# A change to a kernel

A Trainium2 kernel in Tile. Each change is traced through the code before it is run; then its result is given, and at the end why.

## The inputs

From the reference program:

~~~python
D_MODEL = 2048
BATCH = 1
SEQ = 256
DEPTH = 1
ATT_WIDTH = D_MODEL // 2
ATT_HEAD_DIM = 64
ATT_HEADS = ATT_WIDTH // ATT_HEAD_DIM
ATT_KV_HEADS = 4
ATT_KV_WIDTH = ATT_KV_HEADS * ATT_HEAD_DIM
WINDOW = 128
ATT_BLOCK = 128
ML_WIDTH = D_MODEL // 2
ML_HEADS = 4
ML_HEAD_DIM = ML_WIDTH // ML_HEADS
ML_CHUNK = 64
CONV_WIDTH = 4
F_BIAS_LO = 3.0
F_BIAS_HI = 6.0
N_BRANCHES = 2
PEER_HEADS = 8
N_KEYS = 128
N_EXPERTS = N_KEYS * N_KEYS
PEER_KEY_DIM = 128
PEER_TOPK_HALF = 16
PEER_TOPK = 16
PEER_TOKEN_BLOCK = 128
EPS = 1e-6
NEG_INF = -1e30
IN_SIZES = (ATT_WIDTH, ATT_KV_WIDTH, ATT_KV_WIDTH,
            ML_WIDTH, ML_WIDTH, ML_WIDTH, ML_WIDTH, ML_HEADS, ML_HEADS,
            N_BRANCHES * D_MODEL)
IN_WIDTH = sum(IN_SIZES)
F_OFFSET = ATT_WIDTH + 2 * ATT_KV_WIDTH + 4 * ML_WIDTH + ML_HEADS
kernel_name = "hybrid_swa_mlstm_peer_block"
_drawn_inputs = setup_inputs
def setup_inputs(seed: int = 0) -> dict:
    key = jax.random.key(seed)
    ks = jax.random.split(key, 20)
    f32 = jnp.float32
    def nrm(k, shape, scale):
        return jax.random.normal(k, shape, f32) * scale
    Dp = DEPTH
    b_in = nrm(ks[3], (Dp, IN_WIDTH), 0.02)
    b_in = b_in.at[:, F_OFFSET:F_OFFSET + ML_HEADS].add(jnp.linspace(F_BIAS_LO, F_BIAS_HI, ML_HEADS))
    return {
        "x": nrm(ks[0], (BATCH, SEQ, D_MODEL), 1.0),
        "norm_mix_g": 1.0 + nrm(ks[1], (Dp, D_MODEL), 0.02),
        "w_in": nrm(ks[2], (Dp, D_MODEL, IN_WIDTH), D_MODEL ** -0.5),
        "b_in": b_in,
        "conv_w": nrm(ks[4], (Dp, CONV_WIDTH, 2 * ML_WIDTH), CONV_WIDTH ** -0.5),
        "conv_b": nrm(ks[5], (Dp, 2 * ML_WIDTH), 0.02),
        "q_norm_g": 1.0 + nrm(ks[6], (Dp, ATT_HEAD_DIM), 0.02),
        "k_norm_g": 1.0 + nrm(ks[7], (Dp, ATT_HEAD_DIM), 0.02),
        "sinks": nrm(ks[8], (Dp, ATT_HEADS), 0.5),
        "ml_norm_g": 1.0 + nrm(ks[9], (Dp, ML_WIDTH), 0.02),
        "w_proj_att": nrm(ks[10], (Dp, ATT_WIDTH, D_MODEL), ATT_WIDTH ** -0.5),
        "w_proj_ml": nrm(ks[11], (Dp, ML_WIDTH, D_MODEL), ML_WIDTH ** -0.5),
        "w_out": nrm(ks[12], (Dp, D_MODEL, D_MODEL), D_MODEL ** -0.5),
        "norm_ffn_g": 1.0 + nrm(ks[13], (Dp, D_MODEL), 0.02),
        "w_peer_q": nrm(ks[14], (Dp, D_MODEL, PEER_HEADS * 2 * PEER_KEY_DIM), D_MODEL ** -0.5),
        "peer_keys": nrm(ks[15], (Dp, PEER_HEADS, 2, N_KEYS, PEER_KEY_DIM), PEER_KEY_DIM ** -0.5),
        "peer_u": nrm(ks[16], (Dp, N_EXPERTS, D_MODEL), D_MODEL ** -0.5),
        "peer_v": nrm(ks[17], (Dp, N_EXPERTS, D_MODEL), PEER_HEADS ** -0.5),
    }
def setup_inputs(seed=0):
    import zlib
    import numpy as np
    out = dict(_drawn_inputs(seed))
    spreads = {}
    factors = {'norm_mix_g': 2.693,
     'conv_b': 36.402,
     'q_norm_g': 6.733,
     'k_norm_g': 6.597,
     'sinks': 143.628,
     'ml_norm_g': 15.082,
     'norm_ffn_g': 13.741}
    for name, (base, spread) in spreads.items():
        noise = np.random.default_rng([zlib.crc32(name.encode()), seed]).standard_normal(out[name].shape)
        drawn = base * np.exp(spread * noise) if base else spread * noise
        out[name] = __import__('jax').numpy.asarray(drawn.astype(out[name].dtype))
    for name, factor in factors.items():
        out[name] = (out[name] * factor).astype(out[name].dtype)
    return out
~~~

## The kernel

This version passes the check below. Parts that the changes do not touch are left out, as marked.

~~~python
from contextlib import ExitStack
import concourse.bass as bass
import concourse.tile as tile
from concourse import mybir
from concourse._compat import with_exitstack
from concourse.masks import make_identity
F32 = mybir.dt.float32
F32R = mybir.dt.float32r
U32 = mybir.dt.uint32
I32 = mybir.dt.int32
AF = mybir.ActivationFunctionType
OP = mybir.AluOpType
AX = mybir.AxisListType
PSUM = bass.MemoryType.PSUM
DRAM = bass.MemoryType.DRAM
P = 128
T = 256
NT = T // P
D = 2048
KT = D // P
AH, AKV, DH = 16, 4, 64
MH, MD = 4, 256
PH, NK, TOPK = 8, 128, 16
NE = NK
EPS = 1e-6
NEG = -1e30
LOW = -3.0e38
HU = 1024
QU = 512
SP = 32
ND = T - SP
PARTS = P // SP
HD = D // PARTS
@with_exitstack
def hybrid_block_kernel(ctx: ExitStack, tc: tile.TileContext, a, out):
    nc = tc.nc
    V, S, G, PE = nc.vector, nc.scalar, nc.gpsimd, nc.tensor
    cst = ctx.enter_context(tc.tile_pool(name="cst", bufs=1))
    strm = ctx.enter_context(tc.tile_pool(name="strm", bufs=4))
    xx = ctx.enter_context(tc.tile_pool(name="xx", bufs=1))
    dram = ctx.enter_context(tc.tile_pool(name="dram", bufs=1, space=DRAM))
    pmm = ctx.enter_context(tc.tile_pool(name="pmm", bufs=4, space=PSUM))
    psd = ctx.enter_context(tc.tile_pool(name="psd", bufs=4, space=PSUM))
    def pool(stack, name, bufs=1):
        return stack.enter_context(tc.tile_pool(name=name, bufs=bufs, reuse_waits="tile"))
    S.preload_act_table_set("natural_log_exp_and_others")
    ident = cst.tile([P, P], F32, name="ident")
    make_identity(nc, ident)
    ones = cst.tile([P, P], F32, name="ones")
    V.memset(ones, 1.0)
    rb = cst.tile([P, T], F32, name="rb")
    rcol = cst.tile([P, NT], F32, name="rcol")
    gcol = cst.tile([P, 2 * KT], F32, name="gcol")
    nc.sync.dma_start(gcol, a["gcol"])
    def rows(src, n):
        return bass.AP(tensor=src.tensor, offset=src.offset, ap=[[0, P], [1, n]])
    def rsqrt_(dst, src, tmp, n):
        V.tensor_scalar(src, src, 1.0 / n, EPS, op0=OP.mult, op1=OP.add)
        S.activation(dst, src, AF.Ln)
        S.activation(dst, dst, AF.Exp, scale=-0.5)
        V.tensor_mul(tmp, dst, dst)
        V.tensor_mul(tmp, tmp, src)
        V.tensor_scalar(tmp, tmp, -0.5, 1.5, op0=OP.mult, op1=OP.add)
        V.tensor_mul(dst, dst, tmp)
    def sigm(dst, src, nbias=0.0):
        S.activation(dst, src, AF.Exp, scale=-1.0, bias=nbias)
        V.tensor_scalar(dst, dst, 1.0, 1e38, op0=OP.add, op1=OP.min)
        sh = list(dst.shape)
        r = wk.tile(sh, F32, name=f"sr{sh[1]}", bufs=2)
        S.activation(r, dst, AF.Ln)
        S.activation(r, r, AF.Exp, scale=-1.0)
        V.tensor_mul(dst, dst, r)
        V.scalar_tensor_tensor(dst, dst, 2.0, r, op0=OP.subtract, op1=OP.mult, reverse0=True)
    def split(hi, lo, src):
        S.activation(hi, src, AF.Copy)
        V.tensor_sub(lo, src, hi.bitcast(F32))
    def load(src):
        raw = strm.tile([P, HU], F32, name="raw")
        nc.sync.dma_start(raw, src)
        return raw
    def parts_of(raw):
        hi = strm.tile([P, HU], F32R, name="hi", bufs=2)
        lo = strm.tile([P, HU], F32R, name="lo", bufs=2)
        split(hi, lo, raw)
        return hi, lo
    side, later, rows_todo = [], [], []
    pace = [0.0, 0.0]
    row_rate = [0.0]
    def tick():
        f = side.pop(0)
        if callable(f):
            f()
        elif next(f, f) is None:
            side.insert(min(1, len(side)), f)
    def flush():
        while later:
            later.pop(0)()
    def drain():
        flush()
        while side:
            tick()
    def step(parts, consume, rate):
        now = later[:]
        later.clear()
        consume(parts)
        for f in now:
            f()
        pace[0] = min(pace[0] + rate, 4.0)
        while pace[0] >= 1.0 and side:
            pace[0] -= 1.0
            tick()
        if rows_todo:
            pace[1] += row_rate[0]
            if pace[1] >= 1.0:
                pace[1] -= 1.0
                rows_todo.pop(0)()
    def run(units, rate=1.0):
        ready = None
        for u in units:
            nxt = (parts_of(load(u[0])), u[1])
            if ready:
                step(*ready, rate)
            ready = nxt
        if ready:
            step(*ready, rate)
    def ws_units(src, X, evac, kts=KT):
        st = {}
        per = HU // P
        def consume(h):
            def f(parts):
                if h == 0:
                    st["ps"] = pmm.tile([P, QU], F32, name="mm")
                ps = st["ps"]
                hi, lo = parts
                for j in range(per):
                    k = h * per + j
                    w = slice(j * P, (j + 1) * P)
                    PE.matmul(ps, hi[:, w], X[:, k].rearrange("p s t -> p (s t)"), start=(k == 0), stop=False)
                for j in range(per):
                    k = h * per + j
                    w = slice(j * P, (j + 1) * P)
                    PE.matmul(ps[:, :T], lo[:, w], X[:, k, 0], start=False, stop=(k == kts - 1))
                if h == kts // per - 1:
                    evac(ps)
            return f
        return [(src[:, h * HU:(h + 1) * HU], consume(h)) for h in range(kts // per)]
    def wm_units(src, X, evac, pre):
# ... lines 148 to 150 left out
        def consume(h):
            def f(parts):
                if h == 0:
                    st["ps"] = [pmm.tile([P, QU], F32, name="mm") for _ in range(NT)]
                    pre()
                hi, lo = [[part[:, q * QU:(q + 1) * QU] for q in range(per)] for part in parts]
                todo = [(q, t) for q in range(per) for t in range(NT)]
                for q, t in todo:
                    k = h * per + q
                    ts = slice(t * P, (t + 1) * P)
                    PE.matmul(st["ps"][t], xh[:, k, ts], hi[q], start=(k == 0), stop=False)
                    PE.matmul(st["ps"][t], xl[:, k, ts], hi[q], start=False, stop=False)
                for q, t in todo:
                    k = h * per + q
                    ts = slice(t * P, (t + 1) * P)
                    PE.matmul(st["ps"][t], xh[:, k, ts], lo[q], start=False, stop=(k == KT - 1))
                if h == KT // per - 1:
                    for t in range(NT):
                        evac(t, st["ps"][t])
            return f
        return [(src[:, h * HU:(h + 1) * HU], consume(h)) for h in range(KT // per)]
    def total(dst, a_, b_):
        S.activation(dst, b_, AF.Copy)
        V.tensor_add(dst, a_, dst)
    def finish_norm(acc):
        ps = psd.tile([P, QU], F32, name="sd")
        PE.matmul(ps[:, :T], ones, acc, start=True, stop=True)
        nv = wk.tile([P, T], F32, name="nv", tag="b1", bufs=NB["b1"])
        nsc = wk.tile([P, T], F32, name="nsc", tag="b1", bufs=NB["b1"])
        S.activation(nv, ps[:, :T], AF.Copy)
        rsqrt_(rb, nv, nsc, D)
        pc = psd.tile([P, QU], F32, name="sd")
        for t in range(NT):
            PE.transpose(pc[:, t * P:(t + 1) * P], rb[:, t * P:(t + 1) * P], ident)
        V.tensor_copy(rcol, pc[:, 0:T:P])
    x1d = dram.tile([T, D], F32, name="x1d")
    xgd = dram.tile([P, KT, ND], F32, name="xgd")
    exd = dram.tile([SP, PH * TOPK], F32, name="exd")
    X = xx.tile([P, KT, 2, T], F32R, name="X")
    mixer = ExitStack()
    mg = pool(mixer, "mg", 1)
    acol = mg.tile([P, 2 * KT * 6 + 2 * KT], F32, name="acol")
# ... lines 193 to 198 left out
    at = mg.tile([P, KT // 2, 2, T], F32R, name="at")
    mlx = mg.tile([P, KT // 2, 2, T], F32R, name="mlx")
    sqa = mg.tile([P, T], F32, name="sqa")
    wk = pool(mixer, "wk", 2)
    NB = {"b4": 4, "b2": 3, "b1": 6}
    mixs = ExitStack()
    mix = pool(mixs, "mix", 1)
    nbg = mg.tile([P, 2 * KT], F32, name="nbg")
    def load_x(c):
        xt = wk.tile([P, 4, T], F32, name="xt", tag="b4", bufs=NB["b4"])
        nc.sync.dma_start(xt, a["xT"][:, c * 4:(c + 1) * 4])
        return xt
    def norm_x(c):
        xt = xts[c]
        for j in range(4):
            k = c * 4 + j
            sq = wk.tile([P, T], F32, name="sq", tag="b1", bufs=NB["b1"])
# ... lines 216 to 223 left out
            xg = wk.tile([P, T], F32, name="xg", tag="b1", bufs=NB["b1"])
            V.tensor_scalar(xg, xt[:, j], gcol[:, k:k + 1], None, op0=OP.mult)
            split(X[:, k, 0], X[:, k, 1], xg)
    bgt = mix.tile([2 * MH, 1], F32, name="bgt")
    diff = mix.tile([P, P], F32, name="diff")
    tri = mix.tile([P, P], F32, name="tri")
    mskT = mix.tile([P, P], F32, name="mskT")
    msk = mix.tile([P, 2, P], F32, name="msk")
    sel = mix.tile([MH, MH, P], F32, name="sel")
    snk = mix.tile([P, AH], F32, name="snk")
    def mixer_consts():
        nc.sync.dma_start(bgt, a["bgt"])
        G.iota(diff, pattern=[[1, P]], base=0, channel_multiplier=-1, allow_small_or_imprecise_dtypes=True)
        V.tensor_scalar(tri, diff, 0.0, None, op0=OP.is_ge)
        V.tensor_scalar(mskT, diff, 0.0, NEG, op0=OP.is_lt, op1=OP.mult)
        V.tensor_scalar(msk[:, 0], diff, 0.0, NEG, op0=OP.is_le, op1=OP.mult)
        V.tensor_scalar(msk[:, 1], diff, 0.0, NEG, op0=OP.is_gt, op1=OP.mult)
        V.tensor_copy(sel, ident[:MH, :MH].unsqueeze(2).to_broadcast([MH, MH, P]))
        nc.sync.dma_start(snk, rows(a["sinks"], AH))
    gt = mix.tile([P, NT, 2 * MH], F32, name="gt")
    cc = mix.tile([P, 3, MH], F32, name="cc")
    em = mix.tile([P, NT, MH], F32, name="em")
    mr = [mix.tile([MH, 3, P], F32, name=f"mr{i}") for i in range(2)]
    mrow = mr[1]
    def evac_if(ps):
        rows_ = mix.tile([2 * MH, T], F32, name="ifr")
# ... lines 250 to 252 left out
        S.activation(rows_, rows_, AF.Identity, bias=bgt)
        def turn_gates():
            gps = psd.tile([P, QU], F32, name="sd")
            for t in range(NT):
                PE.transpose(gps[:, t * 8:t * 8 + 8], rows_[:, t * P:(t + 1) * P], ident[:2 * MH, :2 * MH])
            V.tensor_copy(gt, gps[:, 0:16].rearrange("p (t g) -> p t g", g=8))
            side.append(gate_chain())
        later.append(turn_gates)
    def gate_chain():
        fg = gt[:, :, 4:8]
        ig = gt[:, :, 0:4]
        lf = mix.tile([P, NT, MH], F32, name="lf")
        lft = mix.tile([P, NT, MH], F32, name="lft")
        V.tensor_scalar(lft, fg, -1.0, None, op0=OP.mult)
        V.tensor_max(lft, lft, fg)
        S.activation(lft, lft, AF.Exp, scale=-1.0)
        S.activation(lft, lft, AF.Ln, bias=1.0)
        V.tensor_scalar(lf, fg, 0.0, None, op0=OP.min)
        V.tensor_sub(lf, lf, lft)
        yield
        bps = psd.tile([P, QU], F32, name="sd")
# ... lines 274 to 276 left out
        bt = mix.tile([P, NT, MH], F32, name="bt")
# ... lines 278 to 281 left out
        cps = psd.tile([P, QU], F32, name="sd")
# ... lines 283 to 286 left out
        r0 = mix.tile([MH, 1], F32, name="r0")
# ... lines 288 to 299 left out
        mps = psd.tile([P, QU], F32, name="sd")
# ... lines 301 to 304 left out
        S.activation(em, em, AF.Exp, scale=-1.0)
    zqk = mix.tile([P, KT, T + 3], F32, name="zqk")
    G.memset(zqk[:, :, 0:3], 0.0)
    mqk = zqk[:, :, 3:]
    def conv(n):
        z = zqk[:, n]
        ac = wk.tile([P, T], F32, name="ac", tag="b1", bufs=NB["b1"])
        S.activation(ac, z[:, 0:T], AF.Identity, bias=cb[:, n:n + 1], scale=cw[:, n, 0:1])
        for j in range(1, 4):
            V.scalar_tensor_tensor(ac, z[:, j:j + T], cw[:, n, j:j + 1], ac, op0=OP.mult, op1=OP.add)
        e = wk.tile([P, T], F32, name="e", tag="b1", bufs=NB["b1"])
        sigm(e, ac)
        V.tensor_mul(mqk[:, n], ac, e)
    def evac_conv(n):
        def f(ps):
            total(mqk[:, n], ps[:, :T], ps[:, T:])
            V.tensor_mul(mqk[:, n], mqk[:, n], rb)
            later.append(lambda: S.activation(mqk[:, n], mqk[:, n], AF.Identity, bias=bz[:, n:n + 1]))
            side.append(lambda: conv(n))
        return f
# ... lines 325 to 347 left out
    units = []
# ... lines 349 to 353 left out
    aqk = mix.tile([P, NT, 1280], F32, name="aqk", tag="aqk")
    av = mix.tile([P, NT, 256], F32, name="av")
    v1 = mix.tile([P, NT, MH, MD + 1], F32, name="v1")
    V.memset(v1[:, :, :, MD:MD + 1], 1.0)
    bt_cur = {}
    def pre_bias(b):
        def f():
            t = wk.tile([P, QU], F32, name="bb")
            nc.sync.dma_start(t, rows(a["bm"][b:b + 1], QU))
            bt_cur[b] = t
        return f
    def evac_wm(b):
        def f(t, ps):
            bb = bt_cur[b]
            def stt(dst, sl):
                V.scalar_tensor_tensor(dst, ps[:, sl] if len(dst.shape) == 2 else
                                       ps[:, sl].rearrange("p (h d) -> p h d", d=MD),
                                       rcol[:, t:t + 1],
                                       bb[:, sl] if len(dst.shape) == 2 else
                                       bb[:, sl].rearrange("p (h d) -> p h d", d=MD),
                                       op0=OP.mult, op1=OP.add)
            if b < 2:
                stt(aqk[:, t, b * QU:(b + 1) * QU], slice(0, QU))
            elif b == 2:
                stt(aqk[:, t, 1024:1280], slice(0, 256))
                stt(av[:, t], slice(256, 512))
            elif b < 5:
                stt(v1[:, t, (b - 3) * 2:(b - 3) * 2 + 2, 0:MD], slice(0, QU))
            else:
                stt(mo[:, t, (b - 5) * QU:(b - 4) * QU], slice(0, QU))
        return f
    units = []
# ... lines 386 to 388 left out
    NQ = AH + AKV
    ss = mix.tile([P, NT, NQ], F32, name="ss")
    sst = mix.tile([P, NT, NQ], F32, name="sst")
    rq = mix.tile([P, NT, NQ], F32, name="rq")
    for t in range(NT):
        for g in range(5):
            sqt = wk.tile([P, 4, DH], F32, name="sq", tag="b1", bufs=NB["b1"])
# ... lines 396 to 399 left out
    qkT = mg.tile([P, AH // 2 + AKV, T], F32, name="qkT", tag="gA")
    qT = qkT[:, 0:AH // 2]
    kT = qkT[:, AH // 2:]
    for t in range(NT):
        ts = slice(t * P, (t + 1) * P)
        for g in range(4):
            src = aqk[:, t, g * 256:(g + 1) * 256].rearrange("p (h d) -> p h d", d=DH)
            V.tensor_mul(src, src, rq[:, t, g * 4:(g + 1) * 4].unsqueeze(2).to_broadcast([P, 4, DH]))
            ps = psd.tile([P, QU], F32, name="sd")
# ... lines 409 to 412 left out
        kd = wk.tile([P, AKV, 2, DH], F32, name="kd", tag="b2", bufs=NB["b2"])
# ... lines 414 to 416 left out
        ps = psd.tile([P, QU], F32, name="sd")
# ... lines 418 to 420 left out
    def attend(t, g):
# ... lines 422 to 424 left out
        s2 = wk.tile([P, 4, T], F32, name="s2", tag="b4", bufs=NB["b4"])
        for hp in range(2):
            ps = psd.tile([P, QU], F32, name="sd")
# ... lines 428 to 439 left out
        mx = wk.tile([P, 3, 4], F32, name="mx")
# ... lines 441 to 452 left out
        po = psd.tile([P, QU], F32, name="sd")
        blocks = range(k0 // P, NT)
        for kb in blocks:
            pt = psd.tile([P, QU], F32, name="sd")
# ... lines 457 to 459 left out
            pT = wk.tile([P, 4, P], F32, name="pT", tag="b2", bufs=NB["b2"])
# ... lines 461 to 471 left out
    mo = mix.tile([P, NT, MH * MD], F32, name="mo", tag="aqk")
    units = []
# ... lines 474 to 477 left out
    mlg = mix.tile([P, MH * MD], F32, name="mlg")
# ... lines 479 to 484 left out
    def mlstm_head(h):
        pm = psd.tile([P, QU], F32, name="sd")
        PE.matmul(pm[:, 0:T], sel[:, h], mrow[:, 0:NT].rearrange("h t q -> h (t q)"), start=True, stop=True)
        yield
        dT = wk.tile([P, 3, P], F32, name="dT")
# ... lines 490 to 494 left out
        ps = psd.tile([P, QU], F32, name="sd")
# ... lines 496 to 503 left out
        sc = MD ** -0.5
# ... lines 505 to 507 left out
        hv = wk.tile([P, NT, MD], F32, name="hv", tag="b2", bufs=NB["b2"])
        sm = wk.tile([P, 4, NT], F32, name="sm")
        yield
        for t in range(NT):
            pn = psd.tile([P, QU], F32, name="sd")
# ... lines 513 to 526 left out
            sq = wk.tile([P, T], F32, name="sq", tag="b1", bufs=NB["b1"])
# ... lines 528 to 533 left out
        pt = psd.tile([P, QU], F32, name="sd")
# ... lines 535 to 541 left out
    gA = mg.tile([P, KT, T], F32, name="gA", tag="gA")
    def sig(dst, ps, n):
        total(dst, ps[:, :T], ps[:, T:])
        V.tensor_mul(dst, dst, rb)
        later.append(lambda: sigm(dst, dst, nbg[:, n:n + 1]))
    def evac_gA(n):
        return lambda ps: sig(gA[:, n], ps, n)
    gm = {}
    def evac_gM(n):
        def f(ps):
            gm[n] = wk.tile([P, T], F32, name="gm", tag="b1", bufs=NB["b1"])
            sig(gm[n], ps, KT + n)
        return f
    def evac_pA(n):
        def f(ps):
            s = wk.tile([P, T], F32, name="pa", tag="b1", bufs=NB["b1"])
            total(s, ps[:, :T], ps[:, T:])
            V.tensor_mul(gA[:, n], s, gA[:, n])
        return f
    def evac_pM(n):
        def f(ps):
            s = wk.tile([P, T], F32, name="pm", tag="b1", bufs=NB["b1"])
            total(s, ps[:, :T], ps[:, T:])
            V.tensor_mul(gm[n], s, gm[n])
            V.tensor_add(gm[n], gm[n], gA[:, n])
            split(mx_[:, n, 0], mx_[:, n, 1], gm[n])
        return f
    units = []
# ... lines 570 to 577 left out
    mx_ = late.tile([P, KT, 2, T], F32R, name="mx_")
    units = []
# ... lines 580 to 587 left out
    X2 = xx.tile([P, KT, 2, T], F32R, name="X")
    stage = {}
    def turn_x1(n, x1, so):
        pt = psd.tile([P, QU], F32, name="sd")
        for t in range(NT):
            PE.transpose(pt[:, t * P:(t + 1) * P], x1[:, t * P:(t + 1) * P], ident)
        V.tensor_copy(so[:, :, (n % 4) * P:(n % 4 + 1) * P],
                      pt[:, 0:T].rearrange("p (t d) -> p t d", d=P))
        if n % 4 == 3:
            c0 = (n - 3) * P
            nc.sync.dma_start(x1d[:, c0:c0 + QU].rearrange("(t p) d -> p t d", p=P), so)
    def evac_out(n):
        def f(ps):
            if n % 4 == 0:
                stage["x"] = wk.tile([P, 4, T], F32, name="xt", tag="b4", bufs=NB["b4"])
                nc.sync.dma_start(stage["x"], a["xT"][:, n:n + 4])
                stage["o"] = wk.tile([P, NT, QU], F32, name="xo", tag="b4", bufs=NB["b4"])
            x1 = stage["x"][:, n % 4]
            V.tensor_add(x1, ps[:, :T], x1)
            V.tensor_add(x1, ps[:, T:], x1)
            sq = wk.tile([P, T], F32, name="sq", tag="b1", bufs=NB["b1"])
            S.activation(sq, x1, AF.Square)
            if n == 0:
                G.tensor_copy(sqa, sq)
            else:
                G.tensor_add(sqa, sqa, sq)
            xg = wk.tile([P, T], F32, name="xg", tag="b1", bufs=NB["b1"])
            V.tensor_scalar(xg, x1, gcol[:, KT + n:KT + n + 1], None, op0=OP.mult)
            split(X2[:, n, 0], X2[:, n, 1], xg)
            S.dma_start(xgd[:, n], xg[:, SP:])
            later.append(lambda so=stage["o"]: turn_x1(n, x1, so))
        return f
    units = []
    for n in range(KT):
        units += ws_units(a["w_o"][n], mx_, evac_out(n))
    run(units)
    flush()
    finish_norm(sqa)
    mixer.close()
    exc = pool(ctx, "exc", 1)
    NS = PH * TOPK
    iot = ones
    G.iota(iot, pattern=[[1, P]], base=0, channel_multiplier=0, allow_small_or_imprecise_dtypes=True)
    gT = exc.tile([P, T], F32, name="gT")
    ngT = exc.tile([P, T], F32, name="ngT")
    i0T = exc.tile([P, T], F32, name="i0T")
    i1T = exc.tile([P, T], F32, name="i1T")
    part = exc.tile([P, 1], F32, name="part")
    for c in range(PARTS):
        V.memset(part[c * SP:(c + 1) * SP], float(c))
    pair = exc.tile([P, SP], F32, name="pair")
    V.tensor_reduce(pair, ident.rearrange("p (c t) -> p t c", c=PARTS), axis=AX.X, op=OP.add)
    NSL = 6
    slab = [exc.tile([P, HD], F32, name=f"slab{j}") for j in range(NSL)]
    NA = 80
    wA = exc.tile([P, NA, ND], F32, name="wA")
    eb = pool(ctx, "eb", 2)
    def load_xg():
        nc.sync.dma_start(wA[:, 0:KT], xgd)
    def norm_xg(c):
        xs = wA[:, 4 * c:4 * c + 4]
        V.tensor_mul(xs, xs, rb[:, SP:].unsqueeze(1).to_broadcast([P, 4, ND]))
    side += [load_xg] + [lambda c=c: norm_xg(c) for c in range(KT // 4)]
    second = []
    tks = ExitStack()
    tk = pool(tks, "tk", 1)
    keysT = tk.tile([P, 2 * PH, NK], F32, name="keysT")
    nc.sync.dma_start(keysT, a["keysT"])
    sc = tk.tile([P, NT, 2 * PH, NK], F32, name="sc")
    st_ = tk.tile([P, NT, 2 * PH, TOPK], F32, name="st_")
    it_ = tk.tile([P, NT, 2 * PH, TOPK], U32, name="it_")
    itf = tk.tile([P, NT, 2 * PH, TOPK], F32, name="itf")
    def top16(vals, ov, oi):
        V.max(out=ov[:, 0:8], in_=vals)
        V.max_index(oi[:, 0:8], ov[:, 0:8], vals)
        V.match_replace(vals, ov[:, 0:8], vals, LOW)
        V.max(out=ov[:, 8:16], in_=vals)
        V.max_index(oi[:, 8:16], ov[:, 8:16], vals)
    def score(n, q):
        p2 = psd.tile([P, QU], F32, name="sd")
        for t in range(NT):
            PE.matmul(p2[:, t * NK:(t + 1) * NK], q[:, t * P:(t + 1) * P], keysT[:, n], start=True, stop=True)
        S.activation(sc[:, :, n], p2[:, 0:NT * NK].rearrange("p (t k) -> p t k", k=NK), AF.Copy)
        for t in range(NT):
            (side, second)[t].append(lambda t=t: top16(sc[:, t, n], st_[:, t, n], it_[:, t, n]))
    def evac_q(n):
        def f(ps):
            q = eb.tile([P, T], F32, name="z")
            total(q, ps[:, :T], ps[:, T:])
            V.tensor_mul(q, q, rb)
            later.append(lambda: score(n, q))
        return f
    W = [wA, None]
    def wv(i):
        return W[0][:, i] if i < NA else W[1][:, i - NA]
    done = {"tok": 0, "e": 0}
    def act_u(i, z):
        k = done["tok"]
        if k < ND:
            S.activation(wv(i)[:, k:], z[:, k:], AF.Gelu)
        if k > 0:
            S.activation(z[:, :k], z[:, :k], AF.Gelu)
            V.tensor_mul(wv(i)[:, :k], wv(i)[:, :k], z[:, :k])
        done["e"] = i + 1
    own = {}
    def u_units(i0, i1):
        st = {}
        per = HU // P
        def consume(i, h):
            def f(parts):
                Xn = own["Xn"]
                if h == 0:
                    st["ps"] = pmm.tile([P, QU], F32, name="mm")
                ps = st["ps"]
                hi, lo = parts
                for j in range(per):
                    k = h * per + j
                    w = slice(j * P, (j + 1) * P)
                    PE.matmul(ps[:, :2 * ND], hi[:, w], Xn[:, k].rearrange("p s t -> p (s t)"),
                              start=(k == 0), stop=False)
                for j in range(per):
                    k = h * per + j
                    w = slice(j * P, (j + 1) * P)
                    PE.matmul(ps[:, :ND], lo[:, w], Xn[:, k, 0], start=False, stop=(k == KT - 1))
                if h == KT // per - 1:
                    z = eb.tile([P, ND], F32, name="z")
                    total(z, ps[:, :ND], ps[:, ND:2 * ND])
                    later.append(lambda: act_u(i, z))
            return f
        return [(a["u"][i][:, h * HU:(h + 1) * HU], consume(i, h)) for i in range(i0, i1) for h in range(KT // per)]
    E0 = 44
    a16 = tk.tile([P, TOPK], F32, name="a16")
    G.iota(a16, pattern=[[1, TOPK]], base=0, channel_multiplier=0, allow_small_or_imprecise_dtypes=True)
    ts_ = tk.tile([P, PH, TOPK], F32, name="ts_")
    po_ = tk.tile([P, PH, TOPK], U32, name="po_")
    ab = tk.tile([P, 2, PH, TOPK], U32, name="ab")
    abf = tk.tile([P, 2, PH, TOPK], F32, name="abf")
    iv = tk.tile([P, 3, NS], F32, name="iv")
    gs = tk.tile([P, 2, PH], F32, name="gs")
    def pick16(t, h):
        cd = tk.tile([P, TOPK, TOPK], F32, name="cd", bufs=2)
        V.tensor_tensor(cd, st_[:, t, 2 * h].unsqueeze(2).to_broadcast([P, TOPK, TOPK]),
                        st_[:, t, 2 * h + 1].unsqueeze(1).to_broadcast([P, TOPK, TOPK]), op=OP.add)
        top16(cd.rearrange("p a b -> p (a b)"), ts_[:, h], po_[:, h])
    def decode(t):
        V.tensor_copy(itf[:, t], it_[:, t])
        V.tensor_scalar(ab[:, 0], po_, 4, None, op0=OP.logical_shift_right)
        V.tensor_scalar(ab[:, 1], po_, 15, None, op0=OP.bitwise_and)
        V.tensor_copy(abf, ab)
    def lookup(t, c, h):
        oh = tk.tile([P, TOPK, TOPK], F32, name="oh", bufs=3)
        V.tensor_tensor(oh, abf[:, c, h].unsqueeze(2).to_broadcast([P, TOPK, TOPK]),
                        a16.unsqueeze(1).to_broadcast([P, TOPK, TOPK]), op=OP.is_equal)
        G.tensor_mul(oh, oh, itf[:, t, 2 * h + c].unsqueeze(1).to_broadcast([P, TOPK, TOPK]))
        V.tensor_reduce(iv[:, c, h * TOPK:(h + 1) * TOPK], oh, axis=AX.X, op=OP.add)
    def gates(t):
        gv = iv[:, 2].rearrange("p (h k) -> p h k", k=TOPK)
        V.tensor_sub(gv, ts_, ts_[:, :, 0:1].to_broadcast([P, PH, TOPK]))
        S.activation(gv, gv, AF.Exp)
        V.tensor_reduce(gs[:, 0], gv, axis=AX.X, op=OP.add)
        V.reciprocal(gs[:, 1], gs[:, 0])
        V.tensor_mul(gv, gv, gs[:, 1].unsqueeze(2).to_broadcast([P, PH, TOPK]))
    def turn(t):
        pi = psd.tile([P, QU], F32, name="sd")
        for c in range(3):
            PE.transpose(pi[:, c * P:(c + 1) * P], iv[:, c], ident)
        V.tensor_copy(i0T[:, t * P:(t + 1) * P], pi[:, 0:P])
        V.tensor_scalar(i1T[:, t * P:(t + 1) * P], pi[:, P:2 * P], -1.0, None, op0=OP.mult)
        V.tensor_copy(gT[:, t * P:(t + 1) * P], pi[:, 2 * P:3 * P])
        V.tensor_scalar(ngT[:, t * P:(t + 1) * P], pi[:, 2 * P:3 * P], -1.0, None, op0=OP.mult)
    keep = tc.keep_in_program_order
    tables = {"u": a["ur"], "v": a["v"].rearrange("e (c d) -> (e c) d", d=HD)}
    def turn_to_grid():
        own["Xn"] = xx.tile([P, KT, 2, ND], F32R, name="X")
        for c in range(KT // 4):
            k = slice(4 * c, 4 * c + 4)
            split(own["Xn"][:, k, 0], own["Xn"][:, k, 1], wA[:, k])
    own["x"] = exc.tile([P, HD], F32, name="ox")
    own["ixf"] = slab[NSL - 2][:, 0:NS]
    own["dots"] = exc.tile([P, NS], F32, name="odots")
    own["ix"] = exc.tile([P, NS], U32, name="oix")
    own["zt"] = exc.tile([P, SP], F32, name="ozt")
    def fetch(table, s):
        ix = own["ix"]
        keep(G.indirect_dma_start(out=slab[s % NSL], out_offset=None, in_=tables[table],
                                  in_offset=bass.IndirectOffsetOnAxis(ap=ix[:, s:s + 1], axis=0)))
    def quarter_rows(dst, src):
        for c in range(PARTS):
            G.dma_start(dst[c * SP:(c + 1) * SP], src[:, c * HD:(c + 1) * HD])
    def own_x():
        quarter_rows(own["x"], x1d[0:SP])
        g = a["grow"]
        quarter_rows(slab[NSL - 1], bass.AP(tensor=g.tensor, offset=g.offset, ap=[[0, SP], [1, D]]))
    def own_index():
        V.tensor_mul(own["x"], own["x"], slab[NSL - 1])
        ef = tk.tile([SP, NS], F32, name="ef")
        V.scalar_tensor_tensor(ef, iv[0:SP, 0], float(NK), iv[0:SP, 1], op0=OP.mult, op1=OP.add)
        G.dma_start(exd, ef)
        for c in range(PARTS):
            G.dma_start(own["ixf"][c * SP:(c + 1) * SP], exd)
    def own_rows():
        V.tensor_scalar(own["ixf"], own["ixf"], float(PARTS), part, op0=OP.mult, op1=OP.add)
        V.tensor_copy(own["ix"], own["ixf"])
        for s in range(NSL):
            fetch("u", s)
        rows_todo.extend([lambda s=s: dot(s) for s in range(NS)])
    def dot(s):
        sl = slab[s % NSL]
        keep(V.scalar_tensor_tensor(sl, sl, 1.0, own["x"], op0=OP.mult, op1=OP.mult,
                                    accum_out=own["dots"][:, s:s + 1]))
        if s + NSL < NS:
            fetch("u", s + NSL)
    def own_weights():
        zt, wt, wgt = own["zt"], slab[0][:, 0:NS], own["dots"]
        zp = psd.tile([P, QU], F32, name="sd")
        PE.matmul(zp[:, 0:SP], own["dots"], pair, start=True, stop=True)
        yield
        V.tensor_mul(zt, zp[:, 0:SP], rb[:, 0:SP])
        S.activation(zt, zt, AF.Gelu)
        V.tensor_mul(wt.rearrange("p (c t) -> p c t", c=PARTS), zt.unsqueeze(1).to_broadcast([P, PARTS, SP]),
                     gT[:, 0:SP].unsqueeze(1).to_broadcast([P, PARTS, SP]))
        yield
        wp = psd.tile([P, QU], F32, name="sd")
        PE.transpose(wp[:, 0:NS], wt, ident)
        V.tensor_copy(wgt, wp[:, 0:NS])
        for s in range(NSL):
            fetch("v", s)
    def add_row(s):
        w = own["dots"][:, s:s + 1]
        if s == 0:
            keep(V.tensor_scalar(own["x"], slab[0], w, None, op0=OP.mult))
        else:
            keep(V.scalar_tensor_tensor(own["x"], slab[s % NSL], w, own["x"], op0=OP.mult, op1=OP.add))
        if s + NSL < NS:
            fetch("v", s + NSL)
    def choose():
        for t in range(NT):
            if t:
                side.extend(second)
            side.extend([lambda t=t, h=h: pick16(t, h) for h in range(PH)])
            side.extend([lambda t=t: decode(t), lambda t=t: gates(t)])
            side.extend([lambda t=t, c=c, h=h: lookup(t, c, h) for c in range(2) for h in range(PH)])
            side.append(lambda t=t: turn(t))
            if t == 0:
                side.extend([own_index] + [lambda: None] * 3 + [own_rows])
        own_x()
    def first(f, u):
        def g(parts):
            f()
            u[1](parts)
        return (u[0], g)
    row_rate[0] = 0.7
    units = []
    for n in range(2 * PH):
        units += ws_units(a["w_pq"][n], X2, evac_q(n))
    ue = u_units(0, E0)
    ue[0] = first(turn_to_grid, ue[0])
    ue[1] = first(choose, ue[1])
    run(units + ue, 0.9)
    drain()
    tks.close()
    wpool = pool(ctx, "wpool", 1)
    W[1] = wpool.tile([P, NE - NA, ND], F32, name="wB")
    TG = 4
    def scatter(t0):
        A = eb.tile([P, TG, NK], F32, name="A")
        B = eb.tile([P, TG, NK], F32, name="B")
        V.tensor_tensor(A, iot.unsqueeze(1).to_broadcast([P, TG, NK]),
                        i0T[:, t0:t0 + TG].unsqueeze(2).to_broadcast([P, TG, NK]), op=OP.is_equal)
        for j in range(TG):
            t = t0 + j
            S.activation(B[:, j], iot, AF.Square, bias=i1T[:, t:t + 1])
            S.activation(B[:, j], B[:, j], AF.Relu, bias=gT[:, t:t + 1], scale=ngT[:, t:t + 1])
        yield
        ps = psd.tile([P, TG, NK], F32, name="sd")
        for j in range(TG):
            PE.matmul(ps[:, j], B[:, j], A[:, j], start=True, stop=True)
        yield
        m = done["e"]
        c0 = t0 - SP
        for s, (lo, hi) in enumerate(((0, NA), (NA, NE))):
            for x0, x1, mul in ((lo, min(max(m, lo), hi), True), (max(min(m, hi), lo), hi, False)):
                if x1 <= x0:
                    continue
                dst = W[s][:, x0 - lo:x1 - lo, c0:c0 + TG].rearrange("p i t -> p t i")
                if mul:
                    V.tensor_mul(dst, ps[:, :, x0:x1], dst)
                else:
                    S.activation(dst, ps[:, :, x0:x1], AF.Copy)
        done["tok"] = c0 + TG
    side += [scatter(t0) for t0 in range(SP, T, TG)]
    run(u_units(E0, NE), 3 * len(side) / (2 * (NE - E0) - 5))
    drain()
    while rows_todo:
        rows_todo.pop(0)()
    NB2 = HU // P
    NR = 8
    EG = 4
    ring = xx.tile([P, NR, 2, ND], F32R, name="X")
    flat = wA.rearrange("p i t -> p (i t)")
    x1 = flat[:, 0:2 * D].rearrange("p (t d) -> p t d", d=D)
    x1s = flat[:, 2 * D:2 * D + HD]
    n0 = P - SP
    oT = [eb.tile([P, 2, ND], F32, name="oT", tag="AB"[j % 2]) for j in range(NB2 // 2)]
    t0 = 2 * D + HD
    outT = [[oT[j // 2][:, j % 2] for j in range(NB2)],
            [flat[:, t0 + j * ND:t0 + (j + 1) * ND] for j in range(NB2)]]
    def load_x1():
        nc.sync.dma_start(x1[0:n0, 0], x1d[SP:P])
        nc.sync.dma_start(x1[:, 1], x1d[P:T])
        for c in range(PARTS):
            nc.sync.dma_start(x1s[c * SP:(c + 1) * SP], x1d[0:SP, c * HD:(c + 1) * HD])
    acc = {}
    def v_consume(i, h):
        def f(parts):
            if i == 0:
                acc[h] = [(psd, pmm)[j % 2].tile([P, QU], F32, name=("sd", "mm")[j % 2]) for j in range(NB2)]
            if i % EG == 0:
                e = slice(i % NR, i % NR + EG)
                src = W[0][:, i:i + EG] if i < NA else W[1][:, i - NA:i - NA + EG]
                split(ring[:, e, 0], ring[:, e, 1], src)
            hi, lo = parts
            both = ring[:, i % NR].rearrange("p s t -> p (s t)")
            for j in range(NB2):
                PE.matmul(acc[h][j][:, :2 * ND], hi[:, j * P:(j + 1) * P], both, start=(i == 0), stop=False)
            for j in range(NB2):
                PE.matmul(acc[h][j][:, :ND], lo[:, j * P:(j + 1) * P], ring[:, i % NR, 0],
                          start=False, stop=(i == NE - 1))
            if i == NE - 1:
                for j in range(NB2):
                    total(outT[h][j], acc[h][j][:, :ND], acc[h][j][:, ND:2 * ND])
        return f
    def finish(q):
        for t in range(NT):
            n = n0 if t == 0 else P
            pt = (psd, pmm)[t].tile([P, QU], F32, name=("sd", "mm")[t])
            for b in range(4):
                src = outT[q // 2][q % 2 * 4 + b]
                PE.transpose(pt[0:n, b * P:(b + 1) * P], src[:, 0:n] if t == 0 else src[:, n0:], ident)
            o = x1[0:n, t, q * QU:(q + 1) * QU]
            V.tensor_add(o, pt[0:n], o)
            nc.sync.dma_start(out[SP:P, q * QU:(q + 1) * QU] if t == 0 else out[P:T, q * QU:(q + 1) * QU], o)
    def own_out():
        V.tensor_add(own["x"], own["x"], x1s)
        for c in range(PARTS):
            nc.sync.dma_start(out[0:SP, c * HD:(c + 1) * HD], own["x"][c * SP:(c + 1) * SP])
    units = [(a["v"][i * P:(i + 1) * P, h * HU:(h + 1) * HU], v_consume(i, h)) for h in range(2) for i in range(NE)]
    ow = own_weights()
    next(ow), next(ow), next(ow, None)
    rows_todo += [lambda s=s: add_row(s) for s in range(NS)]
    row_rate[0] = NS / (len(units) - 12)
    pace[1] = 0.0
    units[NE + 40] = first(load_x1, units[NE + 40])
    units[-3] = first(own_out, units[-3])
    run(units)
    flush()
    assert not rows_todo
    for q in range(4):
        finish(q)
def kernel(**inputs):
    import numpy as np
    import concourse.bacc as bacc
    from concourse.bass_utils import run_bass_kernel_spmd
    z = {k: np.asarray(v)[0] for k, v in inputs.items()}
    cut = np.cumsum([0, 1024, 256, 256, 1024, 1024, 1024, 1024, 4, 4, 4096])
    w, b = z["w_in"], z["b_in"]
    def cols(m, i, j=None):
        return m[..., cut[i]:cut[i + 1 if j is None else j]]
    def stat(m):
        k, n = m.shape
        return np.ascontiguousarray(
            m.reshape(k // P, P, n // P, P).transpose(2, 1, 0, 3)).reshape(n // P, P, k)
    def col(v):
        return v.reshape(-1, P).T
    wt = np.concatenate([cols(w, 0, 3), cols(w, 5, 7)], axis=1)
    bm = np.concatenate([cols(b, 0, 3), cols(b, 5, 7)])
    cw = z["conv_w"]
    acol = np.concatenate([
        col(cols(b, 3, 5)),
        cw.reshape(4, KT, P).transpose(2, 1, 0).reshape(P, KT * 4),
        col(z["conv_b"]),
        col(cols(b, 9)),
        np.tile(z["q_norm_g"], 2)[:, None], np.tile(z["k_norm_g"], 2)[:, None],
        np.zeros((P, 94), np.float32)], axis=1)
    arrays = {
        "xT": z["x"].T.reshape(KT, P, T).transpose(1, 0, 2),
        "gcol": np.concatenate([col(z["norm_mix_g"]), col(z["norm_ffn_g"])], axis=1),
        "acol": acol,
        "w_if": stat(np.pad(cols(w, 7, 9), ((0, 0), (0, P - 8))))[0],
        "bgt": cols(b, 7, 9)[:, None],
        "sinks": z["sinks"][None],
        "mlg": z["ml_norm_g"][None],
        "w_qk": stat(cols(w, 3, 5)),
        "w_g": stat(cols(w, 9)),
        "w_tok": wt.reshape(KT, P, 7, QU).transpose(2, 1, 0, 3).reshape(7, P, KT * QU),
        "bm": bm.reshape(7, QU),
        "w_pa": stat(z["w_proj_att"]),
        "w_pm": stat(z["w_proj_ml"]),
        "w_o": stat(z["w_out"]),
        "w_pq": stat(z["w_peer_q"]),
        "keysT": z["peer_keys"].reshape(2 * PH, NK, P).transpose(2, 0, 1),
        "u": z["peer_u"].reshape(NE, P, KT, P).transpose(0, 3, 2, 1).reshape(NE, P, D),
        "ur": z["peer_u"].reshape(PARTS * NE * P, HD),
        "grow": z["norm_ffn_g"][None],
        "v": z["peer_v"],
    }
    arrays = {k: np.ascontiguousarray(v) for k, v in arrays.items()}
    nc = bacc.Bacc("TRN2", target_bir_lowering=False, num_devices=1)
    aps = {k: nc.dram_tensor(k, v.shape, mybir.dt.from_np(v.dtype), kind="ExternalInput").ap()
           for k, v in arrays.items()}
    o = nc.dram_tensor("out", (T, D), F32, kind="ExternalOutput").ap()
    with tile.TileContext(nc) as tc:
        hybrid_block_kernel(tc, aps, o)
    r = run_bass_kernel_spmd(nc, [arrays], core_ids=[0])
    return r.results[0]["out"].reshape(1, T, D)
~~~

## The check

Each version is built for the chip and then run in the instruction-level simulator with its race detector on. The run must end, and the outputs must be finite and agree with the reference within bounds. A version can fail by a data race, a semaphore race, a deadlock, NaN or inf, wrong values, a read of memory that it has not written, or a refusal by the build. The simulator fills memory that was never written with NaN and refuses most reads of bytes that still belong to an earlier tile. Tile gives a tile its slot at its first write; tiles of one tag take their slots in the order in which the code first writes them, while other ready work may be reordered; a deadlock over slots is found when the kernel is built.

## Change 1, to the kernel above

~~~diff
--- before.py
+++ after.py
@@ -31,6 +31,7 @@
 ND = T - SP
 PARTS = P // SP
 HD = D // PARTS
+ROW = 0.75
 @with_exitstack
 def hybrid_block_kernel(ctx: ExitStack, tc: tile.TileContext, a, out):
     nc = tc.nc
@@ -86,12 +87,15 @@
     side, later, rows_todo = [], [], []
     pace = [0.0, 0.0]
     row_rate = [0.0]
+    def cost(x):
+        return x[0] if isinstance(x, tuple) else 1.0
     def tick():
-        f = side.pop(0)
+        x = side.pop(0)
+        f = x[1] if isinstance(x, tuple) else x
         if callable(f):
             f()
         elif next(f, f) is None:
-            side.insert(min(1, len(side)), f)
+            side.insert(min(1, len(side)), x)
     def flush():
         while later:
             later.pop(0)()
@@ -106,14 +110,15 @@
         for f in now:
             f()
         pace[0] = min(pace[0] + rate, 4.0)
-        while pace[0] >= 1.0 and side:
-            pace[0] -= 1.0
-            tick()
         if rows_todo:
             pace[1] += row_rate[0]
             if pace[1] >= 1.0:
                 pace[1] -= 1.0
+                pace[0] -= ROW
                 rows_todo.pop(0)()
+        while side and pace[0] >= cost(side[0]):
+            pace[0] -= cost(side[0])
+            tick()
     def run(units, rate=1.0):
         ready = None
         for u in units:
@@ -647,11 +652,11 @@
     def norm_xg(c):
         xs = wA[:, 4 * c:4 * c + 4]
         V.tensor_mul(xs, xs, rb[:, SP:].unsqueeze(1).to_broadcast([P, 4, ND]))
-    side += [load_xg] + [lambda c=c: norm_xg(c) for c in range(KT // 4)]
+    side += [(0.1, load_xg)] + [(1.0, lambda c=c: norm_xg(c)) for c in range(KT // 4)]
     second = []
     tks = ExitStack()
     tk = pool(tks, "tk", 1)
-    keysT = tk.tile([P, 2 * PH, NK], F32, name="keysT")
+    keysT = tk.tile([P, 2 * PH, NK], F32, name="keysT", tag="keysT")
     nc.sync.dma_start(keysT, a["keysT"])
     sc = tk.tile([P, NT, 2 * PH, NK], F32, name="sc")
     st_ = tk.tile([P, NT, 2 * PH, TOPK], F32, name="st_")
@@ -669,18 +674,22 @@
             PE.matmul(p2[:, t * NK:(t + 1) * NK], q[:, t * P:(t + 1) * P], keysT[:, n], start=True, stop=True)
         S.activation(sc[:, :, n], p2[:, 0:NT * NK].rearrange("p (t k) -> p t k", k=NK), AF.Copy)
         for t in range(NT):
-            (side, second)[t].append(lambda t=t: top16(sc[:, t, n], st_[:, t, n], it_[:, t, n]))
+            (side, second)[t].append((1.7, lambda t=t: top16(sc[:, t, n], st_[:, t, n], it_[:, t, n])))
     def evac_q(n):
-        def f(ps):
+        def g(ps):
             q = eb.tile([P, T], F32, name="z")
             total(q, ps[:, :T], ps[:, T:])
             V.tensor_mul(q, q, rb)
             later.append(lambda: score(n, q))
-        return f
+        return lambda ps: later.append(lambda: g(ps))
     W = [wA, None]
     def wv(i):
         return W[0][:, i] if i < NA else W[1][:, i - NA]
     done = {"tok": 0, "e": 0}
+    def sum_u(i, ps):
+        z = eb.tile([P, ND], F32, name="z")
+        total(z, ps[:, :ND], ps[:, ND:2 * ND])
+        later.append(lambda: act_u(i, z))
     def act_u(i, z):
         k = done["tok"]
         if k < ND:
@@ -710,36 +719,51 @@
                     w = slice(j * P, (j + 1) * P)
                     PE.matmul(ps[:, :ND], lo[:, w], Xn[:, k, 0], start=False, stop=(k == KT - 1))
                 if h == KT // per - 1:
-                    z = eb.tile([P, ND], F32, name="z")
-                    total(z, ps[:, :ND], ps[:, ND:2 * ND])
-                    later.append(lambda: act_u(i, z))
+                    later.append(lambda: sum_u(i, ps))
             return f
         return [(a["u"][i][:, h * HU:(h + 1) * HU], consume(i, h)) for i in range(i0, i1) for h in range(KT // per)]
-    E0 = 44
+    E0 = 66
     a16 = tk.tile([P, TOPK], F32, name="a16")
     G.iota(a16, pattern=[[1, TOPK]], base=0, channel_multiplier=0, allow_small_or_imprecise_dtypes=True)
     ts_ = tk.tile([P, PH, TOPK], F32, name="ts_")
     po_ = tk.tile([P, PH, TOPK], U32, name="po_")
     ab = tk.tile([P, 2, PH, TOPK], U32, name="ab")
     abf = tk.tile([P, 2, PH, TOPK], F32, name="abf")
+    pf = tk.tile([P, PH, TOPK], F32, name="pf")
     iv = tk.tile([P, 3, NS], F32, name="iv")
     gs = tk.tile([P, 2, PH], F32, name="gs")
+    NC = 4 * TOPK + 12 * 4
     def pick16(t, h):
-        cd = tk.tile([P, TOPK, TOPK], F32, name="cd", bufs=2)
-        V.tensor_tensor(cd, st_[:, t, 2 * h].unsqueeze(2).to_broadcast([P, TOPK, TOPK]),
-                        st_[:, t, 2 * h + 1].unsqueeze(1).to_broadcast([P, TOPK, TOPK]), op=OP.add)
-        top16(cd.rearrange("p a b -> p (a b)"), ts_[:, h], po_[:, h])
+        cd = tk.tile([P, NC], F32, name="cd", bufs=2)
+        s0, s1 = st_[:, t, 2 * h], st_[:, t, 2 * h + 1]
+        for o, a0, a1, nb in ((0, 0, 4, TOPK), (4 * TOPK, 4, TOPK, 4)):
+            n = a1 - a0
+            V.tensor_tensor(cd[:, o:o + n * nb].rearrange("p (a b) -> p a b", b=nb),
+                            s0[:, a0:a1].unsqueeze(2).to_broadcast([P, n, nb]),
+                            s1[:, 0:nb].unsqueeze(1).to_broadcast([P, n, nb]), op=OP.add)
+        top16(cd, ts_[:, h], po_[:, h])
     def decode(t):
         V.tensor_copy(itf[:, t], it_[:, t])
         V.tensor_scalar(ab[:, 0], po_, 4, None, op0=OP.logical_shift_right)
-        V.tensor_scalar(ab[:, 1], po_, 15, None, op0=OP.bitwise_and)
+        V.tensor_scalar(ab[:, 1], po_, 2, None, op0=OP.logical_shift_right)
         V.tensor_copy(abf, ab)
-    def lookup(t, c, h):
-        oh = tk.tile([P, TOPK, TOPK], F32, name="oh", bufs=3)
-        V.tensor_tensor(oh, abf[:, c, h].unsqueeze(2).to_broadcast([P, TOPK, TOPK]),
-                        a16.unsqueeze(1).to_broadcast([P, TOPK, TOPK]), op=OP.is_equal)
-        G.tensor_mul(oh, oh, itf[:, t, 2 * h + c].unsqueeze(1).to_broadcast([P, TOPK, TOPK]))
-        V.tensor_reduce(iv[:, c, h * TOPK:(h + 1) * TOPK], oh, axis=AX.X, op=OP.add)
+        V.tensor_copy(pf, po_)
+        fa, fb = abf[:, 0], abf[:, 1]
+        V.scalar_tensor_tensor(fa, fb, -12.0, fa, op0=OP.add, op1=OP.max)
+        V.scalar_tensor_tensor(fb, fa, -16.0, pf, op0=OP.mult, op1=OP.add)
+        V.scalar_tensor_tensor(pf, fa, -4.0, pf, op0=OP.mult, op1=OP.add)
+        V.scalar_tensor_tensor(fb, pf, -48.0, fb, op0=OP.add, op1=OP.max)
+    HG = PH // 2
+    def lookup(t, c, g):
+        hs = slice(g * HG, (g + 1) * HG)
+        sh = [P, HG, TOPK, TOPK]
+        oh = own["oh"][:, g]
+        V.tensor_tensor(oh, abf[:, c, hs].unsqueeze(3).to_broadcast(sh),
+                        a16.unsqueeze(1).unsqueeze(1).to_broadcast(sh), op=OP.is_equal)
+        src = itf[:, t].rearrange("p (h c) k -> p c h k", c=2)[:, c, hs]
+        G.tensor_mul(oh, oh, src.unsqueeze(2).to_broadcast(sh))
+        yield
+        V.tensor_reduce(iv[:, c, g * HG * TOPK:(g + 1) * HG * TOPK], oh, axis=AX.X, op=OP.add)
     def gates(t):
         gv = iv[:, 2].rearrange("p (h k) -> p h k", k=TOPK)
         V.tensor_sub(gv, ts_, ts_[:, :, 0:1].to_broadcast([P, PH, TOPK]))
@@ -793,7 +817,7 @@
         rows_todo.extend([lambda s=s: dot(s) for s in range(NS)])
     def dot(s):
         sl = slab[s % NSL]
-        keep(V.scalar_tensor_tensor(sl, sl, 1.0, own["x"], op0=OP.mult, op1=OP.mult,
+        (V.scalar_tensor_tensor(sl, sl, 1.0, own["x"], op0=OP.mult, op1=OP.mult,
                                     accum_out=own["dots"][:, s:s + 1]))
         if s + NSL < NS:
             fetch("u", s + NSL)
@@ -815,35 +839,38 @@
     def add_row(s):
         w = own["dots"][:, s:s + 1]
         if s == 0:
-            keep(V.tensor_scalar(own["x"], slab[0], w, None, op0=OP.mult))
+            (V.tensor_scalar(own["x"], slab[0], w, None, op0=OP.mult))
         else:
-            keep(V.scalar_tensor_tensor(own["x"], slab[s % NSL], w, own["x"], op0=OP.mult, op1=OP.add))
+            (V.scalar_tensor_tensor(own["x"], slab[s % NSL], w, own["x"], op0=OP.mult, op1=OP.add))
         if s + NSL < NS:
             fetch("v", s + NSL)
     def choose():
+        own["oh"] = tk.tile([P, 2, HG, TOPK, TOPK], F32, name="oh", tag="keysT")
         for t in range(NT):
             if t:
                 side.extend(second)
-            side.extend([lambda t=t, h=h: pick16(t, h) for h in range(PH)])
-            side.extend([lambda t=t: decode(t), lambda t=t: gates(t)])
-            side.extend([lambda t=t, c=c, h=h: lookup(t, c, h) for c in range(2) for h in range(PH)])
-            side.append(lambda t=t: turn(t))
+            side.extend([(1.9, lambda t=t, h=h: pick16(t, h)) for h in range(PH)])
+            side.extend([(2.6, lambda t=t: decode(t)), (0.9, lambda t=t: gates(t))])
+            side.extend([(1.2, lookup(t, c, g)) for c in range(2) for g in range(2)])
+            side.append((1.3, lambda t=t: turn(t)))
             if t == 0:
-                side.extend([own_index] + [lambda: None] * 3 + [own_rows])
+                side.extend([(1.0, own_index)] + [(1.0, lambda: None)] * 3 + [(0.5, own_rows)])
         own_x()
     def first(f, u):
         def g(parts):
             f()
             u[1](parts)
         return (u[0], g)
-    row_rate[0] = 0.7
+    row_rate[0] = 0.5
+    dve_order = tc.manual_schedule(engines={mybir.EngineType.DVE})
+    dve_order.__enter__()
     units = []
     for n in range(2 * PH):
         units += ws_units(a["w_pq"][n], X2, evac_q(n))
     ue = u_units(0, E0)
     ue[0] = first(turn_to_grid, ue[0])
     ue[1] = first(choose, ue[1])
-    run(units + ue, 0.9)
+    run(units + ue, 1.0)
     drain()
     tks.close()
     wpool = pool(ctx, "wpool", 1)
@@ -869,14 +896,17 @@
             for x0, x1, mul in ((lo, min(max(m, lo), hi), True), (max(min(m, hi), lo), hi, False)):
                 if x1 <= x0:
                     continue
-                dst = W[s][:, x0 - lo:x1 - lo, c0:c0 + TG].rearrange("p i t -> p t i")
+                dst = W[s][:, x0 - lo:x1 - lo, c0:c0 + TG]
+                src = ps[:, :, x0:x1].rearrange("p t i -> p i t")
                 if mul:
-                    V.tensor_mul(dst, ps[:, :, x0:x1], dst)
+                    V.tensor_mul(dst, src, dst)
                 else:
-                    S.activation(dst, ps[:, :, x0:x1], AF.Copy)
+                    S.activation(dst, src, AF.Copy)
         done["tok"] = c0 + TG
-    side += [scatter(t0) for t0 in range(SP, T, TG)]
-    run(u_units(E0, NE), 3 * len(side) / (2 * (NE - E0) - 5))
+    side += [(0.7, scatter(t0)) for t0 in range(SP, T, TG)]
+    left = 2 * (NE - E0) - 6
+    row_rate[0] = len(rows_todo) / left
+    run(u_units(E0, NE), (ROW * len(rows_todo) + 2.1 * len(side)) / left)
     drain()
     while rows_todo:
         rows_todo.pop(0)()
@@ -898,14 +928,16 @@
         for c in range(PARTS):
             nc.sync.dma_start(x1s[c * SP:(c + 1) * SP], x1d[0:SP, c * HD:(c + 1) * HD])
     acc = {}
+    def split_w(i):
+        e = slice(i % NR, i % NR + EG)
+        src = W[0][:, i:i + EG] if i < NA else W[1][:, i - NA:i - NA + EG]
+        split(ring[:, e, 0], ring[:, e, 1], src)
     def v_consume(i, h):
         def f(parts):
             if i == 0:
                 acc[h] = [(psd, pmm)[j % 2].tile([P, QU], F32, name=("sd", "mm")[j % 2]) for j in range(NB2)]
-            if i % EG == 0:
-                e = slice(i % NR, i % NR + EG)
-                src = W[0][:, i:i + EG] if i < NA else W[1][:, i - NA:i - NA + EG]
-                split(ring[:, e, 0], ring[:, e, 1], src)
+            if i % EG == 1:
+                split_w((i - 1 + EG) % NE)
             hi, lo = parts
             both = ring[:, i % NR].rearrange("p s t -> p (s t)")
             for j in range(NB2):
@@ -934,6 +966,7 @@
     units = [(a["v"][i * P:(i + 1) * P, h * HU:(h + 1) * HU], v_consume(i, h)) for h in range(2) for i in range(NE)]
     ow = own_weights()
     next(ow), next(ow), next(ow, None)
+    split_w(0)
     rows_todo += [lambda s=s: add_row(s) for s in range(NS)]
     row_rate[0] = NS / (len(units) - 12)
     pace[1] = 0.0
@@ -944,6 +977,7 @@
     assert not rows_todo
     for q in range(4):
         finish(q)
+    dve_order.__exit__(None, None, None)
 def kernel(**inputs):
     import numpy as np
     import concourse.bacc as bacc
~~~

### Trace

**Step 1. Inventory, in diff order.**
- `ROW`, `cost`, `tick`: `side` entries may be `(cost, f)` tuples.
- `step`: row work runs before side work, and each row takes 0.75 off `pace[0]`.
- `load_xg`, `norm_xg` get costs. `keysT` gets tag "keysT" in `tk`, bufs=1.
- `score` appends costed `top16` tuples to `side` and `second`.
- `evac_q` now defers its sums: one more `later` hop before `score`.
- `sum_u` is likewise deferred by one hop; it reads a `pmm` bank one step later.
- `E0` goes 44 to 66; `pf` is new; `cd` is [P,112]; `decode` has new arithmetic.
- `lookup` is a generator over `own["oh"]`, tag "keysT".
- `dot` and `add_row` lose `keep`; DVE is wrapped in `manual_schedule`.
- `choose` allocates `oh`; rates change.
- `scatter` swaps its view order; `split_w` is issued ahead, over `ring`.

**Step 2. `tick` and the tuples.**
For a tuple, `f = x[1]`. A generator that yields gives None, so `x` is reinserted with its cost at index 1 or at 0 when `side` is empty. A finished generator returns `f`, which is not None, so it is dropped. Bare `gate_chain()` entries cost 1.0. `drain` calls `tick` without regard to pace. `side` stays first-in first-out except for generators moving by one place. The mechanism holds.

**Step 3. Space and the "keysT" slot.**
`keysT` is 16*128*4 = 8192 bytes; `oh` is 2*4*16*16*4 = 8192 bytes. The old `oh` (three of 1024) goes, `cd` shrinks from 1024 to 448 each, and `pf` adds 512. The pool shrinks.
Does the `tile()` call in `choose` evict `keysT` while a `score` still needs it? The slot is taken at the first write, which is in `lookup`, so the call alone evicts nothing. Whether every `score` is emitted before that first write depends on the `later` timing, taken next.

**Step 4. The extra hop in `evac_q`, run for n = 15.**
The lines are `return lambda ps: later.append(lambda: g(ps))` and, inside `g`, `later.append(lambda: score(n, q))`. `step` copies `later` into `now`, clears it, calls `consume(parts)`, and only then runs `now`.
`ws_units` gives two units per n (2048/1024), so n = 15 ends in unit 31; `ue[0]` and `ue[1]` follow.
- Unit 31: `consume` calls the evac; `later = [g(15)]`.
- `ue[0]`: `now = [g(15)]`. `consume` runs `turn_to_grid` and matmuls. Then `g(15)` runs, giving `later = [score(15)]`.
- `ue[1]`: `now = [score(15)]`. `consume` runs `first(choose, ...)`, so `choose()` runs in full, then the matmuls. Only after that does `score(15)` run.

In the old text `evac_q` put `score` directly in `later`, so `score(15)` ran at the end of `ue[0]`, before `choose`. The order is now reversed.

**Step 5. What `choose` queues without `score(15)`.**
For t = 0, `side` holds any remaining `top16` for n ≤ 14, then `pick16(0,0)` to `pick16(0,7)`, `decode(0)`, `gates(0)`, the lookups, `turn(0)`, and the own-row work. For t = 1, `side.extend(second)` copies the entries present now: n = 0 to 14, fifteen of them.
Afterwards `score(15)` does `(side, second)[t].append(...)`. The t = 0 entry lands at the tail of `side`, behind `turn(1)`. The t = 1 entry lands in `second`, which nothing extends from again, so it never runs.

**Step 6. Does anything else write those bytes first?**
`st_` and `it_` are written only by `top16`, through `st_[:, t, n]` and `it_[:, t, n]`. There is no memset.
`pick16(0,7)` has `s0 = st_[:, 0, 14]` and `s1 = st_[:, 0, 15]`. Its first add reads `s1[:, 0:16]`, columns whose only writer is queued later. The side queue cannot overtake: `tick` pops index 0, and plain callables sit ahead. Scheduler reordering cannot help either, as a read traced before the write gets no dependence on it, and a later write is held behind the read.
`decode(0)` likewise copies the whole of `it_[:, 0]`, including the n = 15 slice. `pick16(1,7)` reads `st_[:, 1, 15]`, which no instruction ever writes.
`tk` opens after `mixer.close()`, so these bytes are either virgin (NaN fill) or still marked with an earlier tile. Both are the same class: a read of bytes the tile never had written. This occurs on every schedule.

**Step 7. The "keysT" slot again.**
`score(15)` is emitted in the `ue[1]` step, after `consume` but before that step's side work. `lookup` waits behind `pick16` entries, so the last `keysT` read precedes the first `oh` write in emission. No cycle appears there.

**Step 8. `decode` arithmetic.**
Candidate 63: 63>>4 = 3 and 15-12 = 3, so a = 3; b = 63-48 = 15. Candidate 64: max(4, 16-12) = 4; b = max(0, 64-16-48) = 0. Candidate 111: max(6, 27-12) = 15; b = 111-60-48 = 3. Top-16 pairs satisfy (a+1)(b+1) ≤ 16, so a ≥ 4 needs b ≤ 2. The 112 candidates are sufficient.

**Step 9. `lookup` shapes.**
`abf[:, c, hs].unsqueeze(3)` is [P,4,16,1]; `src.unsqueeze(2)` is [P,4,1,16]; `oh` is [P,4,16,16]. All operands are SBUF, legal for GpSimd. Group g uses half g, and Tile's dependence tracking orders reuse by the next c.

**Step 10. `sum_u`, PSUM and order.**
A `pmm` bank is held one step longer; four exist and each use lasts about three steps of two per expert, so no slot cycle results. The remaining `E0` counts only move work. DVE order without `keep` is covered by `manual_schedule` on DVE; data edges for `slab` are still tracked.

**Step 11. `split_w`.**
`split_w(0)` precedes the run. i = 1 fills slots 4 to 7 from expert 4, i = 5 fills 0 to 3 from 8, and i = 125 gives 128 % 128 = 0, ready for h = 1. At h = 1, i = 125 reads `wA[:, 0:4]`, by then holding `x1` data, into ring slots that no later matmul uses. Harmless.

**Step 12. Weighing.**
The only certain fault is from steps 4 to 6: `choose` snapshots the queues before `score(15)` adds its two `top16` calls. The first instruction to meet it is the add in `pick16(0,7)`, reading `st_[:, 0, 15]`. NaN downstream would be its consequence, and wrong values would come later still. The forecast is a failure by a read of memory not yet written or still holding an earlier tile's data.

Verdict before the run: it reads memory that it has not written, or goes out of bounds (chance of passing: 3 in 100).

### Result

The version read memory that it had not written, or went out of bounds.

~~~text
RuntimeError: Attempt to read data for sbuf tensor st__6815 (id: 999) accessed memory that's potentially conflicting with
  - v1_1193 (line 361, id: 193)
~~~

## Trying a fix

Steps 4 to 6 found it: `st__6815` (id 999) is `st_`, unwritten for n = 15 where `pick16` reads; `v1_1193` (line 361, id 193) is the earlier tile there. `choose` must follow `score(15)`; unit `ue[2]` supplies that for both queues and keeps the deferred sums.

~~~diff
--- before.py
+++ after.py
@@ -870,5 +870,5 @@
     ue = u_units(0, E0)
     ue[0] = first(turn_to_grid, ue[0])
-    ue[1] = first(choose, ue[1])
+    ue[2] = first(choose, ue[2])
     run(units + ue, 1.0)
     drain()
~~~

`score(15)` now runs at the end of `ue[1]`, so both `top16` entries are queued before `choose` in `ue[2]` appends the `pick16` work and copies `second`. No space is added, and 130 units from `ue[2]` on, with `drain`, remain for the queue. The risk is a fault the first one hid: wrong values from the new candidate decoding, or a race around the unpinned `dot` and `add_row`. The decoding checks out by arithmetic and slab edges are tracked, so a pass is likely. Chance of passing: 85 in 100.

The patched version passed the check.

The run confirms that the bytes of the n = 15 slices were the fault, and that the decoding and the unpinned rows pass with it; the patched version was not run on a chip. It does not show which instruction read them. The patch cures the fault and gives up one unit of head start for `choose`. Calling `flush()` at the start of `choose` in `ue[1]` would not serve: `step` has by then moved `score(15)` from `later` into its local `now`, which `flush` does not reach.

## Why change 1 failed

The rule is the code's own queue order: `step` copies `later` before `consume` and runs the copy after it, so each added hop costs one unit. Before the change `evac_q` put `score` straight into `later`, so it ran in `ue[0]`, ahead of `choose`. A chip would be harmed too: by the code, the selection for n = 15 works on stale bytes (not run).

The trace in hindsight. The forecast was right. Step 4 decided it, by running unit 31, `ue[0]` and `ue[1]` by hand; steps 5 and 6 carried it to the missing writer.

Recounted: 16 projections of two units end at unit 31; `second` holds fifteen entries at the copy; `keysT` and `oh` are 8192 bytes each; candidates 63, 64 and 111 decode to (3, 15), (4, 0) and (15, 3).

Step 11 is loose: `load_x1` fills only partitions 0 to 95 of the bytes under `wA[:, 0:4]`, so partitions 96 to 127 still hold old weights there; they were written and no later matmul uses the copy, so "harmless" stands.

The result settles step 6's open alternative between virgin bytes and an earlier tile's: they were an earlier tile's. The message does not name the reading instruction, so `pick16(0,7)` stays likely.

Step 10 rests partly on a guess about what `manual_schedule` guarantees once `keep` is gone. The patched version keeps those lines and passed, which bears the step's verdict out but not its reason.

To carry over. When a change adds a hop to a deferred-work queue, run the last producer by hand, step by step, against any function that copies the queue or enqueues its consumers once.
